# A change to a kernel

A Trainium2 kernel in raw Bass. Each change is traced through the code before it is run; then its result is given, and at the end why.

## The inputs

From the reference program:

~~~python
D_MODEL = 1024
BATCH = 1
SEQ = 512
DEPTH = 1
CHUNK = 64
N_META = 16
Q_BLOCK = 128
ROPE_THETA = 10000.0
EPS = 1e-6
NEG_INF = -1e30
BIG_ID = 2 ** 30
DIFF_HEADS = 4
DIFF_HEAD_DIM = 64
DIFF_V_DIM = 2 * DIFF_HEAD_DIM
DIFF_QK_WIDTH = DIFF_HEADS * 2 * DIFF_HEAD_DIM
DIFF_WIDTH = DIFF_HEADS * DIFF_V_DIM
FOX_HEADS = 8
FOX_HEAD_DIM = 64
FOX_WIDTH = FOX_HEADS * FOX_HEAD_DIM
DQ_OFF = 0
DK_OFF = DQ_OFF + DIFF_QK_WIDTH
DV_OFF = DK_OFF + DIFF_QK_WIDTH
FQ_OFF = DV_OFF + DIFF_WIDTH
FK_OFF = FQ_OFF + FOX_WIDTH
FV_OFF = FK_OFF + FOX_WIDTH
FF_OFF = FV_OFF + FOX_WIDTH
GA_OFF = FF_OFF + FOX_HEADS
GB_OFF = GA_OFF + D_MODEL
IN_COLS = GB_OFF + D_MODEL
PEER_HEADS = 8
PEER_N_KEYS = 128
PEER_N_EXPERTS = PEER_N_KEYS * PEER_N_KEYS
PEER_KEY_DIM = 256
PEER_HALF = PEER_KEY_DIM // 2
PEER_TOPK = 16
PEER_TOKEN_BLOCK = 256
kernel_name = "hybrid_diff_fox_peer_block"
_drawn_inputs = setup_inputs
def setup_inputs(seed: int = 0) -> dict:
    key = jax.random.key(seed)
    ks = jax.random.split(key, 20)
    f32 = jnp.float32
    nrm = lambda k, shape, s: jax.random.normal(k, shape, f32) * s
    gain = lambda k, shape: 1.0 + 0.05 * jax.random.normal(k, shape, f32)
    return {
        "x": jax.random.normal(ks[0], (BATCH, SEQ, D_MODEL), f32),
        "meta_tokens": nrm(ks[1], (N_META, D_MODEL), 1.0),
        "norm_mix_g": gain(ks[2], (DEPTH, D_MODEL)),
        "w_in": nrm(ks[3], (DEPTH, D_MODEL, IN_COLS), D_MODEL ** -0.5),
        "b_gate": nrm(ks[4], (DEPTH, 2 * D_MODEL), 0.02),
        "b_forget": 3.0 + nrm(ks[5], (DEPTH, FOX_HEADS), 0.1),
        "diff_qnorm_g": gain(ks[6], (DEPTH, DIFF_HEAD_DIM)),
        "diff_knorm_g": gain(ks[7], (DEPTH, DIFF_HEAD_DIM)),
        "diff_lambda": nrm(ks[8], (DEPTH, 4, DIFF_HEAD_DIM), 0.1),
        "diff_subln_g": gain(ks[9], (DEPTH, DIFF_V_DIM)),
        "fox_qnorm_g": gain(ks[10], (DEPTH, FOX_HEAD_DIM)),
        "fox_knorm_g": gain(ks[11], (DEPTH, FOX_HEAD_DIM)),
        "w_branch_diff": nrm(ks[12], (DEPTH, DIFF_WIDTH, D_MODEL), DIFF_WIDTH ** -0.5),
        "w_branch_fox": nrm(ks[13], (DEPTH, FOX_WIDTH, D_MODEL), FOX_WIDTH ** -0.5),
        "w_out": nrm(ks[14], (DEPTH, D_MODEL, D_MODEL), D_MODEL ** -0.5),
        "norm_ffn_g": gain(ks[15], (DEPTH, D_MODEL)),
        "peer_w_q": nrm(ks[16], (DEPTH, D_MODEL, PEER_HEADS * PEER_KEY_DIM), D_MODEL ** -0.5),
        "peer_subkeys": nrm(ks[17], (DEPTH, PEER_HEADS, 2, PEER_N_KEYS, PEER_HALF), PEER_HALF ** -0.5),
        "peer_u": nrm(ks[18], (DEPTH, PEER_N_EXPERTS, D_MODEL), D_MODEL ** -0.5),
        "peer_v": nrm(ks[19], (DEPTH, PEER_N_EXPERTS, D_MODEL), 0.5),
    }
def setup_inputs(seed=0):
    import zlib
    import numpy as np
    out = dict(_drawn_inputs(seed))
    spreads = {}
    factors = {'b_gate': 3.981, 'fox_qnorm_g': 2.925, 'fox_knorm_g': 2.909}
    for name, (base, spread) in spreads.items():
        noise = np.random.default_rng([zlib.crc32(name.encode()), seed]).standard_normal(out[name].shape)
        drawn = base * np.exp(spread * noise) if base else spread * noise
        out[name] = __import__('jax').numpy.asarray(drawn.astype(out[name].dtype))
    for name, factor in factors.items():
        out[name] = (out[name] * factor).astype(out[name].dtype)
    return out
~~~

## The kernel

This version passes the check below. Parts that the changes do not touch are left out, as marked.

~~~python
from contextlib import ExitStack
import concourse.bass as bass
from concourse import mybir
ALU = mybir.AluOpType
ACT = mybir.ActivationFunctionType
AX = mybir.AxisListType
F32 = mybir.dt.float32
F32R = mybir.dt.float32r
BF16 = mybir.dt.bfloat16
U32 = mybir.dt.uint32
P = 128
D = 1024
KD = D // P
SEQ = 512
N_META = 16
NT = SEQ // P
KEYS = SEQ + N_META
# ... lines 18 to 21 left out
DH, DV, DPAIRS = 64, 128, 4
N_DIFF, N_FOX = 4, 8
W = 512
DQ, DK, DVO, FQ, FK, FV = (i * W for i in range(6))
FF = 6 * W
GATES = FF + N_FOX
PH, NKEYS, TOPK = 8, 128, 16
SLOTS = PH * TOPK
WSLOTS = 4
WK = 2
# ... lines 32 to 38 stand in the diff
LOWEST = -3.0e38
MASKED = -1.0e30
C_ID, C_TRI, C_MASKD, C_MASKF, C_W = 0, P, 2 * P, 3 * P, 4 * P
K_MIXG, K_FQG, K_FKG, K_SUB, K_ROW0, K_ROW1, K_LSEL, K_LNEG, K_FFNG = 0, 8, 9, 10, 11, 12, 13, 21, 29
K_W = 37
R_QG, R_KG, R_LAM, R_W = 0, DH, 2 * DH, 6 * DH
def build(nc, x, meta, w_in, b_gate, b_forget, w_bd, w_bf, w_out, w_pq, subkeys_t, u_t, v,
          table, cols, rows, rope, gate_map, out):
    with ExitStack() as ctx:
        def sb(name, shape, dt=F32):
# ... lines 49 to 55 stand in the diff
        def carve(names, at=0):
            for name, n in names:
                spans[name] = arena[:, at:at + n]
                at += n
            assert at <= h2T_at
# ... lines 61 to 72 stand in the diff
        at = {}
        end = 0
        for name, n in (("u", EB * D), ("u_hi", EB * D), ("h_hi", KD * SEQ), ("w0", EB * SEQ), ("w_hi0", EB * SEQ),
                        ("w1", EB * SEQ), ("w_hi1", EB * SEQ), ("v0", EB * W), ("v_hi0", EB * W), ("v1", EB * W),
                        ("v_hi1", EB * W), ("g0", EB * SEQ), ("g1", EB * SEQ)):
            at[name] = end
            end += n
        assert end <= h2T_at
        u_whole = over("u_whole", at["u"], [EB, KD, P])
        u_lo = over("u_lo", at["u"], [EB, KD, P], F32R)
        u_hi = over("u_hi", at["u_hi"], [EB, KD, P], F32R)
        h_hi = over("h_hi", at["h_hi"], [KD, SEQ], F32R)
        h_lo = over("h_lo", h2T_at, [KD, SEQ], F32R)
        w_whole = [over(f"w_whole{i}", at[f"w{i}"], [EB, SEQ]) for i in range(2)]
        w_lo = [over(f"w_lo{i}", at[f"w{i}"], [EB, SEQ], F32R) for i in range(2)]
        w_hi = [over(f"w_hi{i}", at[f"w_hi{i}"], [EB, SEQ], F32R) for i in range(2)]
        v_whole = [over(f"v_whole{i}", at[f"v{i}"], [EB, W]) for i in range(2)]
        v_lo = [over(f"v_lo{i}", at[f"v{i}"], [EB, W], F32R) for i in range(2)]
        v_hi = [over(f"v_hi{i}", at[f"v_hi{i}"], [EB, W], F32R) for i in range(2)]
        gates = [over(f"gates{i}", at[f"g{i}"], [GBLK, EB, GT]) for i in range(2)]
        h2T = arena[:, h2T_at:h2T_at + KD * SEQ].rearrange("p (k q) -> p k q", k=KD)
        hs = sb("hs", [P, NT, D])
        ropeC = sb("ropeC", [P, 2, NT + 1, DH])
# ... lines 96 to 117 left out
        slot = sb("slot", [P, 3, P])
        iota16 = sb("iota16", [P, TOPK])
        iota128 = sb("iota128", [P, NKEYS])
        gsum = sb("gsum", [P, 2, PH])
        v_t = v.rearrange("(b j p) n -> b p j n", j=EB, p=P)
        gate_map_t = gate_map.rearrange("b p (n e) t -> n p b (e t)", e=EB)
        xn = [work[:, 0:D], work[:, D:2 * D]]
        xin = [gbuf[:, i, :, :].rearrange("p e t -> p (e t)")[:, 0:D] for i in range(2)]
        xsq = gbuf[:, 0, :, :].rearrange("p e t -> p (e t)")[:, D:2 * D]
        heads = [work[:, 0:W], work[:, 5120:5120 + W]]
        qT = [work[:, 512:1024].rearrange("p (j q) -> p j q", j=DPAIRS),
              work[:, 1024:1536].rearrange("p (j q) -> p j q", j=DPAIRS)]
        qraw = work[:, 1536:2048]
        qA = work[:, 2048:2560]
        probs = [work[:, 1536 + i * KEYS:1536 + (i + 1) * KEYS] for i in range(4)]
        PT = [work[:, 3648 + i * 640:3648 + (i + 1) * 640] for i in range(2)]
        ya, yb = work[:, 5120:5632], work[:, 5632:6144]
        ysq = work[:, 0:W]
        tg = work[:, 0:2048].rearrange("p (n w) -> p n w", n=4)
        merged = work[:, 2048:3072]
        mT = work[:, 3072:4096].rearrange("p (k q) -> p k q", k=KD)
# ... lines 139 to 165 stand in the diff
        Y = ctx.enter_context(nc.psum_tensor("Y", [P, D], F32))
        def bank(i):
            return SC[:, i * W:(i + 1) * W]
        def part_bank(o):
            return (TR[:, :], OV[:, :], Y[:, 0:W], Y[:, W:2 * W])[o % 4]
        def meta_T(c):
            b = (c % 2) * 2 * W
# ... lines 173 to 176 left out
        w_in_sem = [sem(f"w_landed{i}") for i in range(WSLOTS)]
        chunk_done = sem("chunk_done")
# ... lines 179 to 217 left out
        merged_ready = sem("merged_ready")
        mT_psum = sem("mT_psum")
        mT_ready = sem("mT_ready")
        hs_ready = sem("hs_ready")
# ... lines 222 to 229 stand in the diff
        gate_shift = sem("gate_shift")
        gate_exp = sem("gate_exp")
        route_ready = sem("route_ready")
        slot_psum = sem("slot_psum")
        slot_ready = sem("slot_ready")
# ... lines 235 to 237 left out
        gmap_copied = sem("gmap_copied")
# ... lines 239 to 257 left out
        KV = [DK, FK, DVO, FV]
        tiles = [(s * P, P) for s in range(NT)] + [(SEQ, N_META)]
        NKT = len(tiles)
        PASSES = [(NT, 0), (1, 2, 3)]
# ... lines 262 to 295 stand in the diff
            first_chunk[key] = len(all_chunks)
            all_chunks.extend(v[:, k:k + WK, c0:c0 + W] for k in range(0, k_tiles, WK))
        for k, t, a in order:
            if k == "kv":
                add_group((k, a), w_in, KV[a[1]], KD)
            elif k == "q":
                add_group((k, t, a), w_in, (DQ, FQ)[a], KD)
            elif k == "gate":
                add_group((k, t, a), w_in, GATES + a * W, KD)
            elif k == "branch":
                add_group((k, t, a), (w_bd, w_bf)[a // 2], (a % 2) * W, 4)
# ... lines 307 to 313 stand in the diff
            return (0 if p == 0 else 4 * len(PASSES[0])) + g * len(PASSES[p]) + i
        def kv_bank(p, g, i):
            return kv_item(p, g, i) % 4
        head_items = []
        for k, t, a in order:
            if k == "kv" and a[1] < 2:
                head_items += [("k", a[0], a[1], i) for i in range(len(PASSES[a[0]]))]
            elif k == "q":
                head_items.append(("q", t, a))
        head_no = {key: n for n, key in enumerate(head_items)}
        V_ITEMS = [0, 2 * len(PASSES[0])]
        def wait_kv(eng, p, g, i):
# ... lines 326 to 328 left out
            else:
                eng.wait_ge(chunk_done, group_done(KD, "kv", (p, g)))
        N_LOADS = 13
        CONSTS = 16 * N_LOADS
        N_GROUPS = SEQ // G4
        token_order = [NT, 0, 1, 2, 3]
        block = ctx.enter_context(nc.Block())
        @block.sync
        def _(sp):
            def load_x(i, t):
                c0, r = tiles[t]
                src = x[c0:c0 + r, :] if t < NT else meta
                sp.dma_start(xin[i % 2][0:r, :], src).then_inc(x_in[i % 2], 16)
# ... lines 342 to 348 stand in the diff
                      (work[:, 2048:2048 + 2 * P], table[:, 2 * P:C_W]),
                      (ropeC[:, 0, :, :], rope[:, :, 0:DH]), (ropeS[:, 0, :, :], rope[:, :, DH:2 * DH]),
                      (work[:, 4096:4096 + R_W], rows),
                      (subk[:, :, :], subkeys_t),
                      (wf[:, :, :], w_in[:, FF:FF + N_FOX].rearrange("(k p) n -> p k n", p=P)),
                      (bf[:, :], b_forget)]
            consts += [(bgate[32 * n:32 * n + 1, :], b_gate[:, n * W:(n + 1) * W]) for n in range(4)]
            assert len(consts) == N_LOADS
            for dst, src in consts:
                sp.dma_start(dst, src).then_inc(consts_in, 16)
            for n in range(WSLOTS):
                load_chunk(n)
            for i in range(2, NKT):
                sp.wait_ge(xn_ready, i - 1)
                load_x(i, token_order[i])
            for t in range(NT):
                sp.dma_start(hs[:, t, :], x[t * P:(t + 1) * P, :]).then_inc(res_in, 16)
            for n in range(WSLOTS, len(all_chunks)):
                load_chunk(n)
            def load_u(b, j):
                if not (isinstance(b, int) and b == 0):
                    sp.wait_ge(pre_ready, b * EB + (j + 1 - EB))
                sp.dma_start(u_whole[:, j, :, :], u_t[b * EB + j]).then_inc(u_landed[j], 16)
            def load_v(b, h):
                if not (isinstance(b, int) and b == 0):
                    sp.wait_ge(part_ready, b * (2 * NT) + (NT * (h + 1) - 2 * NT))
                sp.dma_start(v_whole[h], v_t[b][:, :, h * W:(h + 1) * W]).then_inc(v_landed[h], 16)
            def load_g(b, parity):
                if not (isinstance(b, int) and b < 2):
                    sp.wait_ge(w_gated, b * EB - EB)
                sp.dma_start(gates[parity].rearrange("p b j t -> p b (j t)"), gate_map_t[b]).then_inc(g_landed[parity], 16)
# ... lines 380 to 389 left out
            sp.wait_ge(chunk_done, group_done(KD, "gate", NT - 1, 3))
# ... lines 391 to 394 left out
            sp.wait_ge(slot_ready, NT)
            load_v(0, 0)
            for i in range(2):
                sp.wait_ge(gmap_stored[i], 16 * (GBLK // 2))
# ... lines 399 to 409 left out
            for t in range(NT):
                sp.wait_ge(part_added, 2 * NT * NB - NT + t + 1)
                sp.dma_start(out[t * P:(t + 1) * P, :], hs[:, t, :]).then_inc(out_stored, 16)
            sp.wait_ge(out_stored, 16 * NT)
        @block.tensor
        def _(pe):
            idm = ident[:, 0:P]
            tri = ident[:, P:2 * P]
            def use_chunks(key, k_tiles, lhs, acc, bias=None):
                if bias is not None:
                    nc.tensor.matmul(acc, *bias, start=True, stop=False)
                for j in range(k_tiles // WK):
                    n = first_chunk[key] + j
                    pe.wait_ge(w_in_sem[n % WSLOTS], 16 * (n // WSLOTS + 1))
                    for i in range(WK):
                        k = j * WK + i
                        mm = nc.tensor.matmul(acc, lhs(k), wring[:, n % WSLOTS, i, :],
                                              start=(k == 0 and bias is None), stop=(k == k_tiles - 1))
                    mm.then_inc(chunk_done, 1)
            def turn(dst, src, r=P):
                for j in range(src.shape[-1] // P):
                    mm = nc.tensor.transpose(dst[:, j * P:j * P + r], src[0:r, j * P:(j + 1) * P], ident[0:r, 0:r])
                return mm
            def headsT(key, r):
                i = head_no[key]
                pe.wait_ge(heads_ready, i + 1)
                if i >= 1:
                    pe.wait_ge(qk_ready, i)
                turn(TR, heads[i % 2], r).then_inc(headsT_ready, 1)
# ... lines 439 to 444 stand in the diff
                    for i, s in enumerate(key_tiles):
                        c0, r = tiles[s]
                        m = kv_item(p, g, i)
                        first = kv_item(p, 0, 0)
# ... lines 449 to 454 left out
                        for b in range(WK):
                            k = j * WK + b
                            mm = nc.tensor.matmul(bank(m % 4)[0:r, :], hT[:, k, c0:c0 + r],
                                                  wring[:, n % WSLOTS, b, :], start=(k == 0), stop=(k == KD - 1))
                        if i == len(key_tiles) - 1:
                            mm.then_inc(chunk_done, 1)
                        elif j == KD // WK - 1:
                            mm.then_inc(kv_ready, 1)
# ... lines 463 to 466 left out
            def forget(t, p):
                pe.wait_ge(qk_ready, head_no[("k", p, 1, len(PASSES[p]) - 1)] + 1)
                for s in PASSES[p]:
                    c0, r = tiles[s]
                    o = TR[0:r, s * N_FOX:(s + 1) * N_FOX]
                    nc.tensor.matmul(o, ones[0:1, 0:r], bf[:, :], start=True, stop=False)
                    for k in range(KD):
                        mm = nc.tensor.matmul(o, hT[:, k, c0:c0 + r], wf[:, k, :], start=False, stop=(k == KD - 1))
                mm.then_inc(f_ready, 1)
                pe.wait_ge(logf_ready, p + 1)
                for s in PASSES[p]:
                    r = tiles[s][1]
                    o = TR[0:r, s * N_FOX:(s + 1) * N_FOX]
                    if s == NT:
                        mm = nc.tensor.matmul(o, tri[0:N_META, 0:N_META], logf[0:N_META, NT, :], start=True, stop=True)
                        continue
                    nc.tensor.matmul(o, ones[0:N_META, :], logf[0:N_META, NT, :], start=True, stop=False)
                    for b in range(s):
                        nc.tensor.matmul(o, ones[:, :], logf[:, b, :], start=False, stop=False)
                    mm = nc.tensor.matmul(o, tri, logf[:, s, :], start=False, stop=True)
                mm.then_inc(cum_ready, 1)
                pe.wait_ge(cum_copied, p + 1)
                for i, s in enumerate(PASSES[p]):
                    r = tiles[s][1]
                    mm = nc.tensor.transpose(TR[0:16, i * P:i * P + r], cum2[0:r, s, :], ident[0:r, 0:r])
                mm.then_inc(cumT_ready, 1)
# ... lines 493 to 498 stand in the diff
            def scores(t, c):
                n, nk = 16 * t + c, (t + 1) * P
                if c >= 2:
                    pe.wait_ge(exp_ready, n - 1)
# ... lines 503 to 508 left out
                b = (c % 2) * 2 * W
# ... lines 510 to 514 left out
                mm = nc.tensor.matmul(accm, query, kT[lo:lo + DH, int(fox), g // 2, SEQ:KEYS], start=True,
                                      stop=not fox)
                if fox:
                    mm = nc.tensor.matmul(accm, decL[g // 4][:, g % 4, :], decR[:, SEQ:KEYS], start=False, stop=True)
                mm.then_inc(scores_ready, 1)
            def probsT(t, u):
# ... lines 521 to 529 left out
                turn(TR, pr[:, 0:nk])
                nc.tensor.transpose(meta_T(c), pr[:, nk:nk + N_META], idm).then_inc(PT_ready, 1)
            def pv(t, u):
# ... lines 533 to 540 left out
                o = OV[:, h * wv:(h + 1) * wv]
                pt = PT[u % 2]
                for s in range(t + 1):
                    nc.tensor.matmul(o, pt[:, s * P:(s + 1) * P], V[:, int(fox), s, h * wv:(h + 1) * wv],
                                     start=(s == 0), stop=False)
                nc.tensor.matmul(o, pt[0:N_META, SEQ:SEQ + P], V[0:N_META, int(fox), NT, h * wv:(h + 1) * wv],
                                 start=False, stop=True).then_inc(pv_done, 1)
            def unit(t, u):
# ... lines 549 to 556 stand in the diff
                    if u >= 1:
                        pv(t, u - 1)
                    probsT(t, u)
                    return
# ... lines 561 to 568 left out
            def heads_out(t, _):
                pv(t, 11)
            def gate_(t, n):
                use_chunks(("gate", t, n), KD, lambda k: hT[:, k, t * P:(t + 1) * P], bank(n),
                           (ones[32 * n:32 * n + 1, :], bgate[32 * n:32 * n + 1, :]))
            def yT_(t, b):
# ... lines 575 to 579 left out
                turn(TR, (ya, yb)[b]).then_inc(yT_psum, 1)
            def branch(t, n):
# ... lines 582 to 584 left out
                use_chunks(("branch", t, n), 4, lambda k: yT[:, b, k, :], bank(n))
            def merge(t, _):
                pe.wait_ge(merged_ready, 2 * t + 2)
                turn(SC, merged).then_inc(mT_psum, 1)
            def out_(t, n):
                pe.wait_ge(mT_ready, t + 1)
                use_chunks(("out", t, n), KD, lambda k: mT[:, k, :], bank(2 + n))
            def h2T_(t, _):
# ... lines 593 to 618 stand in the diff
                    n = t * (P // G4) + m
                    pe.wait_ge(hot2_ready, n + 1)
                    pe.wait_ge(hot1_ready, n + 1)
                    if n >= 2:
                        pe.wait_ge(gmap_copied, n - 1)
                    for i in range(G4):
                        y0 = (n % 2) * W + i * P
                        mm = nc.tensor.matmul(Y[:, y0:y0 + P], onehot[:, n % HOTS, i, 1, :], onehot[:, n % HOTS, i, 0, :],
                                              start=True, stop=True)
                    mm.then_inc(gmap_psum, 1)
            def dense_u(b, j):
# ... lines 630 to 632 left out
                for k in range(KD):
                    nc.tensor.matmul(bank(j), u_hi[:, j, k, :], h_hi[:, k, :], start=(k == 0), stop=False)
                    nc.tensor.matmul(bank(j), u_hi[:, j, k, :], h_lo[:, k, :], start=False, stop=False)
                    mm = nc.tensor.matmul(bank(j), u_lo[:, j, k, :], h_hi[:, k, :], start=False, stop=(k == KD - 1))
                mm.then_inc(pre_ready, 1)
            def dense_v(b, parity, h):
                pe.wait_ge(w_split, b * EB + EB)
                pe.wait_ge(v_split, b * 2 + (h + 1))
                for o in range(NT):
                    if h or not (isinstance(b, int) and b == 0):
                        pe.wait_ge(part_added, b * (2 * NT) + (NT * h + o + 1 - NT))
                    q = slice(o * P, (o + 1) * P)
                    for j in range(EB):
# ... lines 646 to 649 left out
                        mm = nc.tensor.matmul(part_bank(o), w_lo[parity][:, j, q], v_hi[h][:, j, :], start=False, stop=(j == EB - 1))
                    mm.then_inc(part_ready, 1)
# ... lines 652 to 656 left out
            def dense(t, j):
# ... lines 658 to 662 left out
            for i, s in enumerate(token_order):
# ... lines 664 to 667 left out
                turn(SC[:, (i % 2) * D:(i % 2 + 1) * D], xn[i % 2], r).then_inc(xT_ready, 1)
# ... lines 669 to 676 left out
            pe.wait_ge(gmap_copied, N_GROUPS)
# ... lines 678 to 684 left out
        def _(act):
            steps, roots = [0], [0]
            def after(ins):
                steps[0] += 1
                ins.then_inc(act_step, 1)
                act.wait_ge(act_step, steps[0])
            def squares(dst, src, acc=None):
                nc.scalar.activation(dst, src, ACT.Square, accum_out=acc).then_inc(sq_ready, 1)
# ... lines 693 to 696 left out
            def copy(dst, src, signal):
                nc.scalar.activation(dst, src, ACT.Copy).then_inc(signal, 1)
# ... lines 699 to 703 left out
            def kv(t, a):
                p, g = a
                for i, s in enumerate(PASSES[p]):
# ... lines 707 to 710 left out
                    src = bank(kv_bank(p, g, i))
# ... lines 712 to 730 left out
            def q(t, g):
                act.wait_ge(chunk_done, group_done(KD, "q", t, g))
# ... lines 733 to 742 left out
            def unit(t, u):
# ... lines 744 to 755 left out
                copy(PT[u % 2][:, 0:(t + 1) * P], TR[:, 0:(t + 1) * P], PT_copied)
            def heads_out(t, _):
# ... lines 758 to 760 left out
            def gate_(t, n):
                act.wait_ge(ya_ready, t + 1)
                act.wait_ge(chunk_done, group_done(KD, "gate", t, n))
                nc.scalar.activation(tg[:, n, :], bank(n), ACT.Tanh, scale=0.5).then_inc(tanh_ready, 1)
            def merge(t, _):
                act.wait_ge(mT_psum, t + 1)
                copy(mT.rearrange("p k q -> p (k q)"), SC[:, 0:D], mT_ready)
            def h2_(t, _):
                act.wait_ge(hs_ready, 2 * t + 2)
# ... lines 770 to 783 stand in the diff
                g_ = gate[:, n * 2 * TOPK:(n + 1) * 2 * TOPK]
                nc.scalar.activation(g_, g_, ACT.Exp).then_inc(gate_exp, 1)
            def gmap(t, span):
                for m in range(*span):
                    n = t * (P // G4) + m
                    blk, i = divmod(n, GT // G4)
# ... lines 790 to 792 left out
                    copy(gbuf[:, blk % 2, :, i * G4:(i + 1) * G4].rearrange("p e t -> p t e"),
                         Y[:, (n % 2) * W:(n % 2 + 1) * W].rearrange("p (t e) -> p t e", t=G4), gmap_copied)
                    if i == GT // G4 - 1:
                        act.wait_ge(gmap_copied, n + 1)
                        act.dma_start(gate_map[blk], gbuf[:, blk % 2, :, :]).then_inc(gmap_stored[blk % 2], 16)
            def high(dst, src, signal):
                nc.scalar.activation(dst, src, ACT.Copy).then_inc(signal, 1)
# ... lines 800 to 805 left out
            def gelu(b, parity, j):
                act.wait_ge(pre_ready, b * EB + (j + 1))
                if j == 0 and not (isinstance(b, int) and b < 2):
                    act.wait_ge(part_ready, b * (2 * NT) - 2 * NT)
                nc.scalar.activation(w_whole[parity][:, j, :], bank(j), ACT.Gelu).then_inc(act_ready, 1)
# ... lines 811 to 826 left out
            def dense(t, j):
                if j < 0:
                    act.wait_ge(h2T_ready, NT)
                    act.wait_ge(u_landed[0], 16)
                    high(h_hi, h2T[:, :, :], h_high)
# ... lines 832 to 841 left out
            for i, s in enumerate(token_order):
                r = tiles[s][1]
                act.wait_ge(x_in[i % 2], 16 * (i // 2 + 1))
                if i >= 1:
                    act.wait_ge(xn_ready, i)
# ... lines 847 to 853 stand in the diff
                    work_of[k](t, a)
            for j in range(EB - 1):
                w_high_(0, 0, j)
            dense_block(1, 1)
# ... lines 858 to 866 left out
        def _(dve):
            steps, sums = [0], [0]
            def after(ins):
                steps[0] += 1
                ins.then_inc(dve_step, 1)
                dve.wait_ge(dve_step, steps[0])
# ... lines 873 to 883 left out
            def norm_heads(key, r, psum, which, tile, scale):
# ... lines 885 to 900 left out
                for lo, src in ((0, H), (H, 0)):
                    ins = nc.vector.tensor_tensor(v3(qA[0:r, :])[:, :, lo:lo + H], v3(qraw[0:r, :])[:, :, src:src + H],
# ... lines 903 to 905 left out
            def put_T(key, dst, r, gain):
                dve.wait_ge(headsT_ready, head_no[key] + 1)
                src = TR[:, :].rearrange("p (j q) -> p j q", j=DPAIRS)[:, :, 0:r]
                if gain is None:
                    nc.vector.tensor_copy(dst, src).then_inc(qk_ready, 1)
                else:
                    nc.vector.tensor_scalar(dst, src, gain, None, ALU.mult).then_inc(qk_ready, 1)
# ... lines 913 to 927 left out
            def forget(t, p):
                dve.wait_ge(f_ready, p + 1)
                for s in PASSES[p]:
# ... lines 931 to 934 left out
                    ins = nc.vector.tensor_tensor(cum2[0:r, s, 8:16], logf[0:r, s, :], cum2[0:r, s, 8:16],
# ... lines 936 to 938 left out
                for s in PASSES[p]:
                    r = tiles[s][1]
                    ins = nc.vector.tensor_tensor(logf[0:r, s, :], logf[0:r, s, :], cum2[0:r, s, 0:8], ALU.subtract)
# ... lines 942 to 949 left out
                for i, s in enumerate(PASSES[p]):
                    c0, r = tiles[s]
                    src = TR[0:16, i * P:i * P + r]
# ... lines 953 to 973 left out
            def unit(t, u):
# ... lines 975 to 998 left out
                if u == N_DIFF:
                    dve.wait_ge(pv_done, 12 * t + N_DIFF)
                    nc.vector.tensor_copy(ya, OV[:, :]).then_inc(od_copied, 1)
# ... lines 1002 to 1012 left out
            def yT_(t, b):
# ... lines 1014 to 1018 left out
                else:
                    nc.vector.tensor_copy(dst, TR[:, :]).then_inc(yT_ready, 1)
            def merge(t, _):
                for n in range(2):
                    dve.wait_ge(chunk_done, group_done(4, "branch", t, 2 + n))
# ... lines 1024 to 1029 left out
            def out_(t, n):
                dve.wait_ge(chunk_done, group_done(KD, "out", t, n))
                if n == 0 and t == 0:
                    dve.wait_ge(res_in, 16 * NT)
                hb = hs[:, t, n * W:(n + 1) * W]
                nc.vector.scalar_tensor_tensor(out=hb, in0=bank(2 + n), scalar=0.5, in1=hb, op0=ALU.mult,
                                               op1=ALU.add).then_inc(hs_ready, 1)
            def h2_(t, _):
                wait_squares()
                inverse_root(P, 1, D)
                nc.vector.tensor_scalar(h2, hs[:, t, :], rstd[:, 0:1], None, ALU.mult).then_inc(h2_ready, 1)
            def h2T_(t, _):
                dve.wait_ge(h2T_psum, t + 1)
                nc.vector.tensor_tensor(h2T[:, :, t * P:(t + 1) * P], SC[:, 0:D].rearrange("p (k q) -> p k q", k=KD),
                                        small[:, K_FFNG:K_FFNG + KD].unsqueeze(2).to_broadcast([P, KD, P]),
                                        ALU.mult).then_inc(h2T_ready, 1)
            def top16(vals, inds, src, n, signal=None, value=None):
                after(nc.vector.max(vals[:, 0:8], src))
                nc.vector.max_index(inds[:, 0:8], vals[:, 0:8], src)
                ins = nc.vector.match_replace(scrap[:, 0:n], vals[:, 0:8], src, LOWEST)
                if signal is not None:
                    ins.then_inc(signal, 1)
                    dve.wait_ge(signal, value)
                else:
                    after(ins)
                after(nc.vector.max(vals[:, 8:16], scrap[:, 0:n]))
                after(nc.vector.max_index(inds[:, 8:16], vals[:, 8:16], scrap[:, 0:n]))
            def keys(t, n):
# ... lines 1058 to 1064 stand in the diff
                hh = slice(2 * n, 2 * n + 2)
                for h in (2 * n, 2 * n + 1):
                    after(nc.vector.tensor_tensor(cand.rearrange("p (a b) -> p a b", a=TOPK),
                                                  top[:, 2 * h, :].unsqueeze(2).to_broadcast([P, TOPK, TOPK]),
                                                  top[:, 2 * h + 1, :].unsqueeze(1).to_broadcast([P, TOPK, TOPK]),
                                                  ALU.add))
                    top16(best[:, h, :], posn[:, h, :], cand, TOPK * TOPK)
                e0 = n * 2 * TOPK
                if t >= 1 and n == 0:
                    dve.wait_ge(slot_psum, t)
                g2 = gate[:, e0:e0 + 2 * TOPK].rearrange("p (h k) -> p h k", h=2)
                nc.vector.tensor_tensor(g2, best[:, hh, :], best[:, hh, 0:1].to_broadcast([P, 2, TOPK]),
                                        ALU.subtract).then_inc(gate_shift, 1)
# ... lines 1078 to 1084 stand in the diff
                    for h in range(2):
                        ins = nc.vector.tensor_tensor(hot[:, h, :, :],
                                                      posf[:, c, h, :].unsqueeze(2).to_broadcast([P, TOPK, TOPK]),
                                                      iota16[:, :].unsqueeze(1).to_broadcast([P, TOPK, TOPK]),
                                                      ALU.is_equal)
                    after(ins)
                    for h in range(2):
                        ins = nc.vector.tensor_tensor(hot[:, h, :, :], hot[:, h, :, :],
                                                      topf[:, 4 * n + 2 * h + c, :].unsqueeze(1)
                                                      .to_broadcast([P, TOPK, TOPK]), ALU.mult)
                    after(ins)
                    after(nc.vector.tensor_reduce(sel[:, c, e0:e0 + 2 * TOPK],
                                                  hot.rearrange("p h k a -> p (h k) a"), AX.X, ALU.add))
                dve.wait_ge(gate_exp, m + 1)
                after(nc.vector.tensor_reduce(gsum[:, 0, hh], g2, AX.X, ALU.add))
                after(nc.vector.reciprocal(gsum[:, 1, hh], gsum[:, 0, hh]))
                nc.vector.tensor_tensor(g2, g2, gsum[:, 1, hh].unsqueeze(2).to_broadcast([P, 2, TOPK]),
                                        ALU.mult).then_inc(route_ready, 1)
            def slots(t, _):
# ... lines 1104 to 1110 stand in the diff
                for m in range(m0, min(m1, P // G4)):
                    n = t * (P // G4) + m
                    if n >= HOTS:
                        dve.wait_ge(gmap_psum, n - HOTS + 1)
                    for i in range(G4):
                        q_ = m * G4 + i
                        ins = nc.vector.tensor_scalar(onehot[:, n % HOTS, i, 0, :], iota128[:, :],
                                                      slot[:, 0, q_:q_ + 1], slot[:, 2, q_:q_ + 1],
# ... lines 1119 to 1137 left out
            def add_parts(b, h):
                for o in range(NT):
                    dve.wait_ge(part_ready, b * (2 * NT) + (NT * h + o + 1))
                    if not (isinstance(b, int) and b == 0):
                        dve.wait_ge(part_added, b * (2 * NT) + (NT * h + o + 1 - 2 * NT))
# ... lines 1143 to 1159 left out
            def dense(t, j):
                if j < 0:
                    dve.wait_ge(h_high, 1)
                    dve.wait_ge(chunk_done, group_done(KD, "pq", NT - 1, 3))
# ... lines 1164 to 1195 left out
            def put_hT(i):
                c0, r = tiles[token_order[i]]
                dve.wait_ge(xT_ready, i + 1)
                src = SC[:, (i % 2) * D:(i % 2 + 1) * D].rearrange("p (k q) -> p k q", k=KD)[:, :, 0:r]
# ... lines 1200 to 1234 left out
        def _(pool):
# ... lines 1236 to 1240 left out
            for t in range(NT):
                pool.wait_ge(slot_ready, t + 1)
                for m in range(P // G4):
                    n = t * (P // G4) + m
                    if n >= HOTS:
                        pool.wait_ge(gmap_psum, n - HOTS + 1)
# ... lines 1247 to 1300 left out
~~~

## The check

Each version is built for the chip and then run in the instruction-level simulator with its race detector on. The run must end, and the outputs must be finite and agree with the reference within bounds. A version can fail by a data race, a semaphore race, a deadlock, NaN or inf, wrong values, a read of memory that it has not written, or a refusal by the build. The simulator fills memory that was never written with NaN and refuses most reads of bytes that still belong to an earlier tile.

## Change 1, to the kernel above

~~~diff
--- before.py
+++ after.py
@@ -32,7 +32,7 @@
 GT = 32
 GBLK = SEQ // GT
 G4 = 4
-HOTS = 4
+HOTS = 3
 AHEAD = 2
 EB = 4
 NB = NKEYS // EB
@@ -49,7 +49,7 @@
             return ctx.enter_context(nc.sbuf_tensor(name, shape, dt))
         def sem(name):
             return ctx.enter_context(nc.semaphore(name))
-        h2T_at, ARENA = 38144, 38144 + KD * SEQ
+        h2T_at, ARENA = 40064, 40064 + KD * SEQ
         arena = sb("arena", [P, ARENA])
         base = nc.sbuf_base - 4 * ARENA
         spans = {}
@@ -61,12 +61,14 @@
         def over(name, at, dims, dt=F32):
             return nc.alloc_sbuf_tensor_at(name, [P, *dims], dt, offset=base + 4 * at)[:]
         carve((("kT", 2 * DPAIRS * KEYS), ("V", 2 * (NT + 1) * W), ("hT", KD * KEYS), ("wring", WSLOTS * WK * W),
-               ("subk", 2 * PH * NKEYS), ("work", 6144), ("onehot", HOTS * G4 * 2 * P), ("gbuf", 2 * NKEYS * GT)))
+               ("subk", 2 * PH * NKEYS), ("work", 6144), ("choice", 2944), ("onehot", HOTS * G4 * 2 * P), ("gbuf", 2 * NKEYS * GT)))
         kT = spans["kT"].rearrange("p (b j k) -> p b j k", b=2, j=DPAIRS)
         V = spans["V"].rearrange("p (b s w) -> p b s w", b=2, s=NT + 1)
         hT = spans["hT"].rearrange("p (k q) -> p k q", k=KD)
         wring = spans["wring"].rearrange("p (s k w) -> p s k w", s=WSLOTS, k=WK)
+        wring_T = spans["wring"].rearrange("p (s k w) -> p s k w", s=WSLOTS, k=KD)
         subk = spans["subk"].rearrange("p (n k) -> p n k", n=2 * PH)
+        choice = spans["choice"]
         work = spans["work"]
         gbuf = spans["gbuf"].rearrange("p (b e t) -> p b e t", b=2, e=NKEYS)
         onehot = spans["onehot"].rearrange("p (b x c k) -> p b x c k", b=HOTS, x=G4, c=2)
@@ -139,27 +141,26 @@
         yT = work[:, 4096:5120].rearrange("p (b k q) -> p b k q", b=2, k=4)
         hsq = work[:, 5120:6144]
         h2 = work[:, 0:1024]
-        pq = work[:, 1024:2048].rearrange("p (b w) -> p b w", b=2)
-        pqT = work[:, 2048:2560].rearrange("p (j q) -> p j q", j=4)
-        scrap = work[:, 2560:2816]
-        cand = work[:, 2816:3072]
-        hot = work[:, 3072:3584].rearrange("p (h k a) -> p h k a", h=2, k=TOPK)
+        pqT = choice[:, 0:1024].rearrange("p (b j q) -> p b j q", b=2, j=4)
+        scrap = choice[:, 1024:1280]
+        cand = choice[:, 1280:1536]
+        hot = choice[:, 1280:1792].rearrange("p (h k a) -> p h k a", h=2, k=TOPK)
         decL = [work[0:16, 0:W].rearrange("p (h q) -> p h q", h=4),
                 work[0:16, 5632:5632 + W].rearrange("p (h q) -> p h q", h=4)]
         def routing(at, dt, *dims):
             n = 1
             for d in dims:
                 n *= d
-            v = work[:, at:at + n] if dt is F32 else work[:, at:at + n].bitcast(dt)
+            v = choice[:, at:at + n] if dt is F32 else choice[:, at:at + n].bitcast(dt)
             names = "abc"[:len(dims)]
             return v.rearrange(f"p ({' '.join(names)}) -> p {' '.join(names)}", **dict(zip(names, dims)))
-        top = routing(5120, F32, 2 * PH, TOPK)
-        topi = routing(5376, U32, 2 * PH, TOPK)
-        topf = routing(5632, F32, 2 * PH, TOPK)
-        best = routing(5888, F32, PH, TOPK)
-        posn = routing(6016, U32, PH, TOPK)
-        posa = routing(3584, U32, 2, 2, TOPK)
-        posf = routing(3648, F32, 2, 2, TOPK)
+        top = routing(1920, F32, 2 * PH, TOPK)
+        topi = routing(2176, U32, 2 * PH, TOPK)
+        topf = routing(2432, F32, 2 * PH, TOPK)
+        best = routing(2688, F32, PH, TOPK)
+        posn = routing(2816, U32, PH, TOPK)
+        posa = routing(1792, U32, 2, 2, TOPK)
+        posf = routing(1856, F32, 2, 2, TOPK)
         SC = ctx.enter_context(nc.psum_tensor("SC", [P, 4 * W], F32))
         TR = ctx.enter_context(nc.psum_tensor("TR", [P, W], F32))
         OV = ctx.enter_context(nc.psum_tensor("OV", [P, W], F32))
@@ -222,8 +223,6 @@
         h2_ready = sem("h2_ready")
         h2T_psum = sem("h2T_psum")
         h2T_ready = sem("h2T_ready")
-        pq_copied = sem("pq_copied")
-        pqT_psum = sem("pqT_psum")
         pqT_copied = sem("pqT_copied")
         key_scores = sem("key_scores")
         keys_taken = sem("keys_taken")
@@ -262,34 +261,37 @@
         KV = [DK, FK, DVO, FV]
         front = ([("q", 0), ("q", 1), ("qT", 0), ("qT", 1)] + [("unit", u) for u in range(12)] + [("heads_out", 0)]
                  + [("gate", n) for n in range(4)] + [("yT", 0), ("yT", 1)]
-                 + [("branch", n) for n in range(4)] + [("merge", 0), ("out", 0), ("out", 1), ("h2", 0), ("h2T", 0)]
-                 + [p for n in range(4) for p in (("pq", n), ("keys", n), ("route", n))])
+                 + [("branch", n) for n in range(4)] + [("merge", 0), ("out", 0), ("out", 1), ("h2", 0), ("h2T", 0)])
+        choose = [("pq", 0)]
+        for n in range(4):
+            choose += ([("pq", n + 1)] if n < 3 else []) + [("keys", n), ("route", n)]
         cost = {"kv": 20, "kT": 4, "forget": 8, "q": 8, "qT": 3, "unit": 5, "heads_out": 5, "gate": 7, "yT": 2,
-                "branch": 4, "merge": 5, "out": 7, "h2": 4, "h2T": 3, "pq": 7, "keys": 9, "route": 8, "dense": 5}
+                "branch": 4, "merge": 5, "out": 7, "h2": 4, "h2T": 3, "pq": 7, "keys": 9, "route": 8, "dense": 5,
+                "slots": 2, "gmap": 1.5}
         def kv_pieces(p):
             return [("kv", (p, 0)), ("kT", (p, 0)), ("kv", (p, 1)), ("kT", (p, 1)), ("kv", (p, 2)), ("kv", (p, 3)),
                     ("forget", p)]
-        def gates_and_front(t):
-            pieces = []
+        def choice_and_front(t):
+            groups = P // G4
+            side = [(k, t, a) for k, a in choose] + [("slots", t, 0)]
             if t + 1 < NT:
-                pieces = (kv_pieces(1) if t == 0 else []) + front
+                side += [("gmap", t, (m, m + 1)) for m in range(groups)]
+                pieces = [(k, t + 1, a) for k, a in (kv_pieces(1) if t == 0 else []) + front]
             else:
-                pieces = [("dense", j) for j in range(-1, EB)]
-            groups = P // G4
-            total, done, e, order = sum(cost[k] for k, _ in pieces), 0, 0, [("slots", t, 0)]
-            for k, a in pieces:
-                done += cost[k]
-                order.append((k, t + 1, a))
-                e1 = groups * done // total
-                if e1 > e:
-                    order.append(("gmap", t, (e, e1)))
-                    e = e1
-            if e < groups:
-                order.append(("gmap", t, (e, groups)))
-            return order
+                order, side = side, [("gmap", t, (m, m + 1)) for m in range(groups)]
+                pieces = [("dense", t, j) for j in range(-1, EB)]
+            spread = sum(cost[k] for k, _, _ in side) / sum(cost[k] for k, _, _ in pieces)
+            order, due = ([] if t + 1 < NT else order), 0
+            for piece in pieces:
+                order.append(piece)
+                due += spread * cost[piece[0]]
+                while side and due >= cost[side[0][0]] / 2:
+                    due -= cost[side[0][0]]
+                    order.append(side.pop(0))
+            return order + side
         order = [(k, 0, a) for k, a in kv_pieces(0) + front]
         for t in range(NT):
-            order += gates_and_front(t)
+            order += choice_and_front(t)
         all_chunks, first_chunk = [], {}
         def add_group(key, w, c0, k_tiles):
             v = w.rearrange("(k p) n -> p k n", p=P)
@@ -307,7 +309,9 @@
             elif k == "out":
                 add_group((k, t, a), w_out, a * W, KD)
             elif k == "pq":
-                add_group((k, t, a), w_pq, a * W, KD)
+                first_chunk[k, t, a] = len(all_chunks)
+                cols_pq = w_pq.rearrange("(k p) n -> p k n", p=P)
+                all_chunks.extend(cols_pq[:, :, a * W + j * P:a * W + (j + 1) * P] for j in range(W // P))
         def group_done(k_tiles, *key):
             return first_chunk[key] + k_tiles // WK
         def kv_item(p, g, i):
@@ -342,7 +346,8 @@
             def load_chunk(n):
                 if n >= WSLOTS:
                     sp.wait_ge(chunk_done, n - WSLOTS + 1)
-                sp.dma_start(wring[:, n % WSLOTS, :, :], all_chunks[n]).then_inc(w_in_sem[n % WSLOTS], 16)
+                slot_ = (wring if all_chunks[n].shape[1] == WK else wring_T)[:, n % WSLOTS, :, :]
+                sp.dma_start(slot_, all_chunks[n]).then_inc(w_in_sem[n % WSLOTS], 16)
             load_x(0, token_order[0])
             load_x(1, token_order[1])
             consts = [(small[:, :], cols), (ident[:, :], table[:, 0:2 * P]),
@@ -439,6 +444,8 @@
             def kv(t, a):
                 p, g = a
                 key_tiles = PASSES[p]
+                if (p, g) == (1, 0):
+                    pe.wait_ge(h2T_ready, 1)
                 for j in range(KD // WK):
                     n = first_chunk[("kv", a)] + j
                     pe.wait_ge(w_in_sem[n % WSLOTS], 16 * (n // WSLOTS + 1))
@@ -493,6 +500,8 @@
             def q(t, g):
                 if g == 0 and t < 2:
                     pe.wait_ge(v_copied, 2 * sum(len(x_) for x_ in PASSES[0:t + 1]))
+                if g == 0 and t >= 2:
+                    pe.wait_ge(h2T_ready, t)
                 use_chunks(("q", t, g), KD, lambda k: hT[:, k, t * P:(t + 1) * P], bank(g))
             def qT_(t, g):
                 headsT(("q", t, g), P)
@@ -549,8 +558,6 @@
                 if u == 0:
                     pe.wait_ge(qk_ready, head_no[("q", t, 1)] + 1)
                     pe.wait_ge(dec_ready, t + 1 + (2 if t else 1))
-                    if t >= 1:
-                        pe.wait_ge(keys_taken, 4 * t)
                 if u < N_DIFF:
                     scores(t, 2 * u)
                     scores(t, 2 * u + 1)
@@ -593,26 +600,32 @@
                 pe.wait_ge(h2_ready, t + 1)
                 turn(SC, h2).then_inc(h2T_psum, 1)
             def pq_(t, n):
+                m = 4 * t + n
                 pe.wait_ge(h2T_ready, t + 1)
-                if n >= 2:
-                    pe.wait_ge(pq_copied, 4 * t + n - 1)
-                use_chunks(("pq", t, n), KD, lambda k: h2T[:, k, t * P:(t + 1) * P], bank(2 + n % 2))
+                if n >= 1:
+                    pe.wait_ge(pqT_copied, m)
+                elif t >= 1:
+                    pe.wait_ge(gmap_copied, t * (P // G4))
+                for j in range(W // P):
+                    c = first_chunk["pq", t, n] + j
+                    pe.wait_ge(w_in_sem[c % WSLOTS], 16 * (c // WSLOTS + 1))
+                    for k in range(KD):
+                        mm = nc.tensor.matmul(Y[:, j * P:(j + 1) * P], wring_T[:, c % WSLOTS, k, :],
+                                              h2T[:, k, t * P:(t + 1) * P], start=(k == 0), stop=(k == KD - 1))
+                    mm.then_inc(chunk_done, 1)
             def keys(t, n):
                 m = 4 * t + n
-                pe.wait_ge(pq_copied, m + 1)
-                turn(TR, pq[:, n % 2, :]).then_inc(pqT_psum, 1)
                 pe.wait_ge(pqT_copied, m + 1)
                 if m >= 1:
                     pe.wait_ge(keys_taken, m)
                 for j in range(4):
-                    mm = nc.tensor.matmul(OV[:, j * P:(j + 1) * P], pqT[:, j, :], subk[:, 4 * n + j, :],
+                    mm = nc.tensor.matmul(Y[:, W + j * P:W + (j + 1) * P], pqT[:, n % 2, j, :], subk[:, 4 * n + j, :],
                                           start=True, stop=True)
                 mm.then_inc(key_scores, 1)
             def slots(t, _):
                 pe.wait_ge(route_ready, 4 * t + 4)
-                pe.wait_ge(pqT_copied, 4 * t + 4)
                 for c, src in enumerate((sel[:, 0, :], sel[:, 1, :], gate[:, :])):
-                    mm = nc.tensor.transpose(TR[:, c * P:(c + 1) * P], src, idm)
+                    mm = nc.tensor.transpose(Y[:, c * P:(c + 1) * P], src, idm)
                 mm.then_inc(slot_psum, 1)
             def gmap(t, span):
                 for m in range(*span):
@@ -770,14 +783,11 @@
                 squares(hsq, hs[:, t, :], ss[:, 0:1])
                 root(P, 1)
             def pq_(t, n):
+                m = 4 * t + n
                 act.wait_ge(chunk_done, group_done(KD, "pq", t, n))
-                copy(pq[:, n % 2, :], bank(2 + n % 2), pq_copied)
-            def keys(t, n):
-                m = 4 * t + n
-                act.wait_ge(pqT_psum, m + 1)
-                if m >= 1:
-                    act.wait_ge(key_scores, m)
-                copy(pqT.rearrange("p j q -> p (j q)"), TR[:, :], pqT_copied)
+                if m >= 2:
+                    act.wait_ge(key_scores, m - 1)
+                copy(pqT[:, n % 2, :, :].rearrange("p j q -> p (j q)"), Y[:, 0:W], pqT_copied)
             def route(t, n):
                 m = 4 * t + n
                 act.wait_ge(gate_shift, m + 1)
@@ -847,7 +857,7 @@
                 squares(xsq[0:r, :], xin[i % 2][0:r, :], ss[0:r, 0:1])
                 root(r, 1)
             work_of = {"kv": kv, "kT": kT_, "forget": forget, "q": q, "unit": unit, "heads_out": heads_out, "gate": gate_,
-                       "merge": merge, "h2": h2_, "pq": pq_, "keys": keys, "route": route,
+                       "merge": merge, "h2": h2_, "pq": pq_, "route": route,
                        "gmap": gmap, "dense": dense}
             for k, t, a in order:
                 if k in work_of:
@@ -1058,7 +1068,7 @@
                 m = 4 * t + n
                 dve.wait_ge(key_scores, m + 1)
                 for j in range(4):
-                    top16(top[:, 4 * n + j, :], topi[:, 4 * n + j, :], OV[:, j * P:(j + 1) * P], NKEYS,
+                    top16(top[:, 4 * n + j, :], topi[:, 4 * n + j, :], Y[:, W + j * P:W + (j + 1) * P], NKEYS,
                           keys_taken if j == 3 else None, m + 1)
             def route(t, n):
                 m = 4 * t + n
@@ -1078,7 +1088,7 @@
                 nc.vector.tensor_copy(topf[:, 4 * n:4 * n + 4, :], topi[:, 4 * n:4 * n + 4, :])
                 nc.vector.tensor_scalar(posa[:, 0, :, :], posn[:, hh, :], 4, None, ALU.logical_shift_right)
                 after(nc.vector.tensor_scalar(posa[:, 1, :, :], posn[:, hh, :], TOPK - 1, None, ALU.bitwise_and))
-                after(nc.vector.tensor_copy(work[:, 3648:3712], work[:, 3584:3648].bitcast(U32)))
+                after(nc.vector.tensor_copy(choice[:, 1856:1920], choice[:, 1792:1856].bitcast(U32)))
                 if m == 0:
                     dve.wait_ge(iota_ready, 2)
                 for c in range(2):
@@ -1104,7 +1114,7 @@
                 dve.wait_ge(slot_psum, t + 1)
                 if t:
                     dve.wait_ge(hot2_ready, t * (P // G4))
-                nc.vector.tensor_copy(slot[:, :, :].rearrange("p c q -> p (c q)"), TR[:, 0:3 * P]).then_inc(slot_ready, 1)
+                nc.vector.tensor_copy(slot[:, :, :].rearrange("p c q -> p (c q)"), Y[:, 0:3 * P]).then_inc(slot_ready, 1)
                 dve.wait_ge(slot_ready, t + 1)
             def gmap(t, span):
                 m0, m1 = (m + AHEAD if m else 0 for m in span)
~~~

### Trace

1. Hunks in order.
- `HOTS` 4 to 3: slots of `onehot`.
- `h2T_at` 38144 to 40064; a new 2944-word `choice` span and the `wring_T` view.
- `pqT`, `scrap`, `cand`, `hot` and the routing tables move from `work` to `choice`; `pq` goes; `hot` now overlaps `cand`.
- `pq_copied` and `pqT_psum` removed.
- `choice_and_front` interleaves the choice of tile t with the front of tile t+1.
- pq chunks become [P, 8, 128], loaded through `wring_T`.
- PE: new `h2T_ready` waits in kv and q; the `keys_taken` wait leaves `unit`; pq, keys and slots move to PSUM `Y`.
- ACT: `pq_` copies `Y` to `pqT`; its `keys` goes.
- DVE: reads of `OV`/`TR` become reads of `Y`; one copy renamed to `choice`.

2. Does the carve fit? 4224 + 5120 + 4224 + 4096 + 2048 + 6144 = 25856; `choice` ends at 28800, `onehot` (3·4·256 = 3072) at 31872, `gbuf` (8192) at 40064. That equals `h2T_at`, so the assert holds. Growth is 1920 words, 7680 bytes per partition. The arena is 176640 bytes, `hs` 16384, `ropeC` 2560; lines 96 to 117 are left out, so the total against the roughly 208 KiB that the Trainium skill's SBUF page calls usable cannot be formed.

3. Inside `choice`: `pqT` 0–1024, `scrap` –1280, `cand` 1280–1536, `hot` 1280–1792, `posa` –1856, `posf` –1920, `top` –2176, `topi` –2432, `topf` –2688, `best` –2816, `posn` –2944. Sizes match. The renamed copy, `choice[:, 1856:1920]` from `choice[:, 1792:1856]`, is `posa` to `posf`.

4. Can `hot` overwrite `cand` while it is read? The last readers of `cand` are `max`, `max_index` and `match_replace` in `top16`; `match_replace` goes through `after(ins)`, and two more `after` steps follow on scrap. The first `hot` write comes later still, after the `posa` and `posf` steps. In the other direction the `tensor_reduce` reading `hot` is under `after` before the next route writes `cand`. Both directions are ordered.

5. pq orientation. Matmul is `lhsT.T @ rhs`: stationary `wring_T[:, slot, k, :]` is [k, 128 columns], moving `h2T` is [k, 128 tokens], so `Y[:, j*P:(j+1)*P]` is column by token, what the former transpose gave. `keys` takes `pqT[:, n % 2, j, :]` as stationary and yields token by key, as before. Four groups share bank 0 of `Y`; each ends before the next `start`. The Trainium skill's PSUM page says the clear covers bits over the whole bank and not data, so finished groups keep their values.

6. Ring counts. A pq group adds W // P = 4 chunks, and `group_done(KD, ...)` adds KD // WK = 4: equal. PE raises `chunk_done` once per j, and its wait is `16 * (c // WSLOTS + 1)`. A slot is 1024 words in either view; `shape[1]` is 2 for ordinary chunks and 8 for pq, so the view is chosen correctly. `all_chunks` is filled from the same `order` that drives PE.

7. `Y` bank 0. pq(0,0), m = 0: no earlier user of `Y` is printed. n = 1 waits `pqT_copied` 1, the copy of n = 0. For t = 1, n = 0 waits `gmap_copied` 32, all groups of tile 0, whose one-hots needed `slot_ready`. Slots(t) on PE follows keys(t,3), where PE waited `pqT_copied` 4t+4, so dropping the repeat costs nothing. The first gmap of a tile waits for hot flags, which follow the `Y[:, 0:3 * P]` copy to `slot`.

8. `Y` bank 1. keys m waits `keys_taken` m, raised by `match_replace` of j = 3, the last instruction there reading PSUM. keys(1,0) comes after the `gmap_copied` 32 wait of pq(1,0). An odd gmap group follows DVE's hot flags, later than its key reads. While ACT copies bank 0, PE writes only bank 1; pq(n+1) waits for that copy.

9. `pqT` reuse. ACT pq m ≥ 2 waits `key_scores` m−1, meaning keys m−2 is finished, the last reader of that parity (4t keeps n and m in parity). In order pq0, pq1, keys0, route0, pq2, keys1, ..., keys0 precedes pq2, so no cycle forms.

10. What did the removed `keys_taken, 4*t` wait cover? `OV`, formerly filled by keys, is now free of it; the tile's previous `OV` copies feed `ya` and `yb`, which PE transposes in yT before branch. `TR`: yT's copy precedes branch reading `yT`; the wait is in left-out lines 582 to 584. `SC` banks 0 and 1 hold h2T's transpose until DVE reads it: q waits `h2T_ready` t for t ≥ 2, and kv (1,0) waits 1. q(1,·) follows kv pass 1 and the `v_copied` wait. Banks 2 and 3: DVE reads out(t−1) before `h2_ready`, which PE waited for in `h2T_`. Every prior reader is covered.

11. Does the front of tile t+1 trample live choice data in `work`? pq, the tables and scratch are all outside `work` now. `h2` is read by PE before `h2T_psum`, which DVE waits for before `heads` is rewritten. `sel` and `gate` are guarded by `slot_psum` t before tile t's first write.

12. `HOTS = 3` with `AHEAD = 2`. Span (0,1) makes groups 0 to 2; span (1,2) makes group 3 and waits `gmap_psum` 1; span (m, m+1) makes m+2 and waits 32t+m, groups up to m−1, from earlier pieces on PE. Span (31,32) clips to nothing. At t = 1, group 34 waits 32. Three slots suffice without a cycle; Pool uses the same wait.

13. Dense overlays: `v0` 20480–22528 lies in `work`, loaded after `slot_ready` NT. `v1` 24576–26624 and `v_hi1` reach `choice`, `g0` and `g1` reach `onehot` and `gbuf`; the printed `gmap_stored` waits precede lines 399 to 409, where those loads stand. For t = 3 the order is all choice, slots, then dense with gmap; `h2T` split waits `chunk_done` of pq(3,3), its last reader.

14. Forecast: no fault is established. The riskiest new access is PE's pq write to `Y` bank 0 after gmap, closed by `pe.wait_ge(gmap_copied, t * (P // G4))`. The remaining doubt is the SBUF total and the left-out lines. A pass is the likelier result.

Verdict before the run: it passes the check (chance of passing: 84 in 100).

### Result

The version passed the check.

## Why change 1 passed

A near version failed with a data race:

~~~text
PsumBankConflict: PSUM bank conflict (core 0): DVE READ(SC) and the earlier PE WRITE(SC) both use PSUM bank 0, partitions 0-31, and nothing orders them: the earlier instruction is PE instruction #379 and engine DVE is only synchronized with PE instructions through #371.
Prior Instruction I-1370 :  PE Matmult out=[dt.float32@SC_set:[[2048, 128], [1, 512]]] in=[dt.float32@arena_set+15104:[[44160, 128], [1, 512]], dt.float32@arena_set+11056:[[44160, 128], [1, 128]]] start_tensor_calc=False stop_tensor_calc=False tile_size=(128, 128) tile_position=(0, 0) 
[cut]
~~~

From that version to this one (the hunks that bear on the fault; 3 others are left out):

~~~diff
--- before.py
+++ after.py
@@ -441,4 +445,6 @@
                 p, g = a
                 key_tiles = PASSES[p]
+                if (p, g) == (1, 0):
+                    pe.wait_ge(h2T_ready, 1)
                 for j in range(KD // WK):
                     n = first_chunk[("kv", a)] + j
@@ -495,4 +501,6 @@
                 if g == 0 and t < 2:
                     pe.wait_ge(v_copied, 2 * sum(len(x_) for x_ in PASSES[0:t + 1]))
+                if g == 0 and t >= 2:
+                    pe.wait_ge(h2T_ready, t)
                 use_chunks(("q", t, g), KD, lambda k: hT[:, k, t * P:(t + 1) * P], bank(g))
             def qT_(t, g):
@@ -599,11 +607,10 @@
                 elif t >= 1:
                     pe.wait_ge(gmap_copied, t * (P // G4))
-                for i in range(KD // WK):
-                    c = first_chunk["pq", t, n] + i
+                for j in range(W // P):
+                    c = first_chunk["pq", t, n] + j
                     pe.wait_ge(w_in_sem[c % WSLOTS], 16 * (c // WSLOTS + 1))
-                    for k in range(i * WK, (i + 1) * WK):
-                        for j in range(4):
-                            mm = nc.tensor.matmul(Y[:, j * P:(j + 1) * P], wring[:, c % WSLOTS, k % WK, j * P:(j + 1) * P],
-                                                  h2T[:, k, t * P:(t + 1) * P], start=(k == 0), stop=(k == KD - 1))
+                    for k in range(KD):
+                        mm = nc.tensor.matmul(Y[:, j * P:(j + 1) * P], wring_T[:, c % WSLOTS, k, :],
+                                              h2T[:, k, t * P:(t + 1) * P], start=(k == 0), stop=(k == KD - 1))
                     mm.then_inc(chunk_done, 1)
             def keys(t, n):
~~~

The easiest place to break was bank 0 of `SC`. `h2T_` writes it with `turn(SC, h2)`, and DVE reads it into `h2T`. Previously the pieces that followed on PE were pq and keys of the same tile, and `pq_` begins with `pe.wait_ge(h2T_ready, t + 1)`. The new order lets kv or q of the next tile come first, and both write `bank(0)`.

Two added waits close this: `pe.wait_ge(h2T_ready, 1)` in kv (1,0), and `pe.wait_ge(h2T_ready, t)` in q for t ≥ 2. q of tile 1 follows kv pass 1 on PE.

The near version lacks both. Its message names a DVE read of `SC` against PE instruction #379, a 512-column matmul into `SC`, with DVE synchronized only through #371; the operand at `arena` + 11056 is `hT[:, 3, 128:256]`, so this is k = 3 of tile 1, the eighth matmul of kv (1,0), and #371, eight earlier, fits the last transpose of `h2T_`, the one the DVE `h2T` read waits for. The rule, from the message, is that two engines on one PSUM bank must be ordered; the Trainium skill's PSUM page gives it per bank and quadrant.

The near version also ran four pq groups interleaved in one bank of `Y`, each with `start=(k == 0)`. By that page a later start clears the others' bits, so sums would be lost; not run, since the race stopped it first. The new loop finishes each group before the next.

On a chip. No chip run of this version is shown, and a pass in the simulator leaves that open.

The trace in hindsight. Step 10 decided it: it named the `SC` banks and both `h2T_ready` waits. Step 5 closed the accumulation risk by "each ends before the next `start`", which holds.

Step 13's ranges hold: by the `at` loop `w1` is 16384–18432, `v0` 20480–22528, `v1` 24576–26624 and `g0` 28672–30720. So `v0` stays inside `work`, and `v1` reaches `choice`, which begins at 25856.

Step 12 holds: `n - HOTS + 1` with n = 32t+m+2 gives the count 32t+m, and its "groups up to m−1" numbers groups within the tile, which is 32t+m−1 over all tiles.

The result settles the SBUF total in step 2. Steps 2, 10 and 13 leaned partly on left-out lines.

To carry over. When a reordering moves a piece away from the one that followed it, list the waits that the old follower made, and check that the new follower on that engine makes them before writing the same PSUM bank.
